# A change to a kernel

A Trainium2 kernel in raw Bass. Each change is traced through the code before it is run; then its result is given, and at the end why.

## The inputs

From the reference program:

~~~python
D_MODEL = 1024
BATCH = 1
SEQ = 256
DEPTH = 1
SB_WIDTH = D_MODEL // 2
SB_HEAD_DIM = 64
SB_HEADS = SB_WIDTH // SB_HEAD_DIM
SB_BLOCK = 128
HGRN_WIDTH = D_MODEL // 2
HGRN_HEAD_DIM = 128
HGRN_HEADS = HGRN_WIDTH // HGRN_HEAD_DIM
HGRN_CHUNK = 64
N_EXPERTS = 32
TOP_K = 4
D_FF = D_MODEL
SWIGLU_ALPHA = 1.702
SWIGLU_LIMIT = 7.0
EXPERT_BLOCK = 128
DEEPNORM_ALPHA = (2 * DEPTH) ** 0.25
DEEPNORM_BETA = (8 * DEPTH) ** -0.25
LN_EPS = 1e-5
RMS_EPS = 1e-6
IN_SPLITS = (SB_WIDTH, SB_WIDTH, SB_WIDTH, HGRN_WIDTH, HGRN_WIDTH, HGRN_WIDTH, HGRN_WIDTH, D_MODEL, D_MODEL)
IN_WIDTH = sum(IN_SPLITS)
GRID_W = 64
HEAD_DIM = 64
NA_HEADS = D_MODEL // 256
NA_WIDTH = NA_HEADS * HEAD_DIM
NA_KR_MAX = 8
NA_KC = 16
MLA_HEADS = D_MODEL // 128
MLA_NOPE = 64
MLA_ROPE = 32
MLA_V = 64
MLA_Q_RANK = 384
MLA_KV_RANK = 256
MLA_WIDTH = MLA_HEADS * MLA_V
ROPE_THETA = 10000.0
Q_BLOCK = 128
CONV_WIDTH = D_MODEL // 4
CONV_K = 3
D_MIX = NA_WIDTH + MLA_WIDTH + CONV_WIDTH
EPS = 1e-6
def setup_inputs(seed=0):
    out = dict(first_inputs(seed))
    for name, value in second_inputs(seed + 1).items():
        if name != "x":
            out[name + "_2"] = value
    return out
def setup_inputs(seed=0):
    import zlib
    import numpy as np
    out = dict(_drawn_inputs(seed))
    spreads = {}
    factors = {'hgrn_lb_logits': 8.0,
     'hgrn_norm_g': 6.514,
     'router_b': 6.779,
     'expert_b_up': 8.0,
     'expert_b_down': 8.0,
     'norm1_g_2': 3.602,
     'norm2_g_2': 3.8,
     'na_q_g_2': 8.0,
     'na_k_g_2': 8.0,
     'na_rpb_2': 8.0,
     'mla_q_a_g_2': 8.0,
     'mla_kv_a_g_2': 4.115,
     'mla_qn_g_2': 8.0,
     'mla_kn_g_2': 8.0,
     'mla_qr_g_2': 8.0,
     'mla_kr_g_2': 8.0,
     'conv_b_2': 64.0,
     'out_norm_g_2': 3.978}
    for name, (base, spread) in spreads.items():
        noise = np.random.default_rng([zlib.crc32(name.encode()), seed]).standard_normal(out[name].shape)
        drawn = base * np.exp(spread * noise) if base else spread * noise
        out[name] = __import__('jax').numpy.asarray(drawn.astype(out[name].dtype))
    for name, factor in factors.items():
        out[name] = (out[name] * factor).astype(out[name].dtype)
    return out
~~~

## The kernel

This version passes the check below. Parts that the changes do not touch are left out, as marked.

~~~python
from contextlib import ExitStack
import numpy as np
import concourse.bass as bass
from concourse import mybir
F32 = mybir.dt.float32
I32 = mybir.dt.int32
U32 = mybir.dt.uint32
R32 = mybir.dt.float32r
ALU = mybir.AluOpType
ACT = mybir.ActivationFunctionType
AX = mybir.AxisListType
P = 128
T = 256
TT = T // P
D = 1024
KD = D // P
CH = 256
# ... lines 18 to 26 left out
E = 32
# ... lines 28 to 32 left out
PER = 12
# ... lines 34 to 37 left out
PAIR = 2 * CHUNKS
# ... lines 39 to 42 left out
UP_CHUNKS = 4
NA = 4
# ... lines 45 to 67 left out
    def link(ins):
        c[1] += 1
        ins.then_inc(c[0], 1)
        eng.wait_ge(c[0], c[1])
# ... lines 72 to 74 left out
    def link(ins):
        c[0] += 1
        assert c[0] <= per
        ins.then_inc(sem, 1)
        eng.wait_ge(sem, base + c[0])
# ... lines 80 to 107 left out
SPLITS = [("in", i, half) for i in range(N_IN) for half in range(2)]
S_BRANCH = len(SPLITS)
SPLITS += [("branch", c, half) for c in (2, 3) for half in range(2)]
S_OUT = len(SPLITS)
# ... lines 112 to 151 left out
PROJ = (1, 2, 3, 4, 8, 9, 10, 11)
BLOCKS = (0, 2, 4, 6, 1, 3, 5, 7)
# ... lines 154 to 157 left out
L_OUT = 12
# ... lines 159 to 185 left out
def high_half(nc, k, act, n):
# ... lines 187 to 192 left out
    if n >= 4:
        act.wait_ge(k.half_used, n - 3)
# ... lines 195 to 207 left out
PASSES = ((0, 0), (0, 1), (1, 0))
# ... lines 209 to 215 left out
        last = nc.tensor.matmul(k.ps[g:g + 32, 7, :].rearrange("p (s n) -> p s n", s=2),
                                k.cwin[:, q, 31 - pair:63 - pair], w[:, :, q, :], start=(pair == 0 and q < 4),
                                stop=(pair == N_ADA - 1 and q >= 4), skip_group_check=True)
# ... lines 219 to 222 left out
        last = nc.tensor.matmul(k.ps[:, 6, m * 32:(m + 1) * 32], k.ada_acc[:, m * P:(m + 1) * P], k.pick[:, :],
                                start=True, stop=True)
    last.then_inc(k.ada_summed, 1)
def load_last(k, sp, lo, hi):
    for i in range(lo, min(hi, N_LAST)):
        src, kt, n = k.last[i]
        if i >= len(LATE):
            sp.wait_ge(k.last_used, i - len(LATE) + 1)
# ... lines 231 to 247 left out
def transpose_tokens(nc, k, out, x, first, n, wait=None):
# ... lines 249 to 262 left out
def first_mix(nc, k, a):
    sem = k.sem
    rows_in, consts, x_in2 = sem("rows_in"), sem("consts"), sem("x_in_2")
    xT_done, x_high, x_low, half_used, evac = sem("xT_done"), k.x_high, k.x_low, k.half_used, k.evac
# ... lines 267 to 269 left out
    o_done, o_copied, on_ready, turned = (sem(n) for n in ("hg_out", "hg_copied", "hg_normed", "hg_turned"))
# ... lines 271 to 276 left out
    small = k.small
    ss, root, rs = small[:, 0:8], small[:, 8:16], small[:, 16:24]
# ... lines 279 to 283 left out
    with k.ctx_block("first_mix") as blk:
# ... lines 285 to 331 left out
        def _(pe):
# ... lines 333 to 349 left out
            def z(g):
# ... lines 351 to 354 left out
                for b in range(2):
# ... lines 356 to 358 left out
                    last = nc.tensor.matmul(k.ps[:, bank, T:T + P], key[:, P:T], q[:, P:T], start=False, stop=False,
                                            skip_group_check=True)
                last.then_inc(z_done, 1)
            def keep_sums(g):
                pe.wait_ge(lk_ready, g + 1)
                for b in range(2):
                    bank, lk = pair[g % 2][b], k.lk[g % 2]
                    nc.tensor.matmul(k.ps[:, bank, 0:T], k.tri[:, :], lk[:, b, 0:T], start=False, stop=False,
                                     skip_group_check=True)
                    nc.tensor.matmul(k.ps[:, bank, P:T], k.ones[:, :], lk[:, b, T:T + P], start=False, stop=False,
                                     skip_group_check=True)
                    last = nc.tensor.matmul(k.ps[:, bank, T:T + P], k.tri[:, :], lk[:, b, T:T + P], start=False, stop=True,
                                            skip_group_check=True)
# ... lines 372 to 394 left out
            def first_half(half):
                w = [v[:, half, :].rearrange("p (q c) -> p q c", c=CH) for v in (k.whi1, k.wlo1)]
                xs = (k.xhi, k.xlo)
# ... lines 398 to 407 left out
                last.then_inc(half_used, 1)
            def chunk_half(i, half):
# ... lines 410 to 413 left out
                xs = (k.xhi, k.xlo)
# ... lines 415 to 425 left out
                last.then_inc(half_used, 1)
# ... lines 427 to 434 left out
            for i in range(N_IN):
                for half in range(2):
# ... lines 437 to 466 left out
                    if at == (20, 1):
                        pe.wait_ge(on_ready, 1)
                        pe.wait_ge(o_evac, 3)
                        transpose_tokens(nc, k, k.flat[:, 1536:2560], k.on, 0, HEADS).then_inc(turned, 1)
# ... lines 471 to 473 left out
        def _(act):
            def evacuate(i):
                act.wait_ge(half_used, 2 * i + 2)
# ... lines 477 to 498 left out
            def decays(h):
                act.wait_ge(diff, h + 1)
                nc.scalar.activation(k.X[h % 2], k.X[h % 2], ACT.Exp).then_inc(expd, 1)
            def logs(g):
# ... lines 503 to 506 left out
                nc.scalar.activation(el, el, ACT.Ln, bias=1.0).then_inc(l_ready, 1)
# ... lines 508 to 531 left out
            for i in range(N_IN):
# ... lines 533 to 548 left out
                if i == 18:
                    act.wait_ge(sums, 1)
                    nc.scalar.activation(root, ss, ACT.Sqrt, bias=k.eps[:, 1:2], scale=1.0 / P).then_inc(roots, 1)
# ... lines 552 to 560 left out
        def _(dve):
# ... lines 562 to 707 left out
            dve.wait_ge(turned, 1)
# ... lines 709 to 733 left out
def fill(nc, k, bank, moving, n):
    for _ in range(n):
        nc.tensor.matmul(k.ps[:, bank, 0:moving.shape[-1]], k.ident[:, :], moving, start=True, stop=True)
def branches(nc, k, a):
    sem = k.sem
    merged, out_done, h_ready, hT_last = (sem(n) for n in ("merged", "out_tile", "h_ready", "hT_last"))
    var, root, hT_done, hT_ready = k.ln_var, k.ln_root, k.turned, k.hT_ready
# ... lines 741 to 744 left out
    gates, m, hT, xs = k.gates, k.xT, k.hT1, (k.xhi, k.xlo)
    ms = [[v[:, 4:8, :], v[:, 0:4, :]] for v in xs]
    lg, m8, ix, ixf, one_hot, ex = k.lg, k.m8, k.ix, k.ixf, k.one_hot, k.ex
    bank = ((4, 5), (2, 3))
    with k.ctx_block("branches") as blk:
        @blk.sync
        def _(sp):
# ... lines 752 to 755 left out
            sp.wait_ge(k.w_low1, S_OUT)
# ... lines 757 to 763 left out
            for c in (1, 2):
                sp.wait_ge(k.w_low1, S_OUT + 4 * c)
# ... lines 766 to 770 left out
        def _(pe):
# ... lines 772 to 796 left out
            for c in (2, 3):
                for half in range(2):
# ... lines 799 to 806 left out
                    last.then_inc(k.half_used, 1)
# ... lines 808 to 818 left out
            for n in range(S_OUT, S_OUT + 4):
                pe.wait_ge(k.x_low, X_M + SPLITS[n][2])
                out_half(n, range(TT)).then_inc(k.half_used, 1)
# ... lines 822 to 849 left out
        def _(act):
# ... lines 851 to 857 left out
            act.dma_start(k.g1, a["ln1_g"][0:1, :].to_broadcast([P, D])).then_inc(k.ln_in, 16)
            act.dma_start(k.b1, a["ln1_b"][0:1, :].to_broadcast([P, D])).then_inc(k.ln_in, 16)
            act_copy(nc, xs[0][:, 0:4, :], k.hgT).then_inc(k.x_high, 1)
            for n in range(S_BRANCH, S_OUT):
                high_half(nc, k, act, n)
            for n, row in enumerate((GATE1, GATE2)):
                for m in range(KD):
                    ins = nc.scalar.activation(k.diag[n][:, m * P:(m + 1) * P], k.ident[:, :], ACT.Copy,
                                               scale=k.mod[:, row + m:row + m + 1])
# ... lines 867 to 873 left out
            for t in range(TT):
                act.wait_ge(var, t + 1)
                nc.scalar.activation(k.root[:, t:t + 1], k.mv[:, t, 1:2], ACT.Sqrt, bias=k.eps[:, 0:1]).then_inc(root, 1)
# ... lines 877 to 879 left out
            for t in range(TT):
                act.wait_ge(negmax, t + 1)
                nc.scalar.activation(ex[:, t, :], lg[:, t, :], ACT.Exp, bias=k.small[:, t:t + 1]).then_inc(expd, 1)
# ... lines 883 to 920 left out
        def _(dve):
# ... lines 922 to 933 left out
            for c in range(2):
                f = k.flat[:, 2048 + c * 1024:2048 + (c + 1) * 1024].rearrange("p (m t) -> p m t", t=T)
                g = gates[:, 8 + 4 * c:12 + 4 * c, :]
                dve.wait_ge(k.half_used, S_BRANCH + 2 * c + 2)
# ... lines 938 to 953 left out
            def normed(t):
                nc.vector.bn_aggr(k.mv[:, t, :], k.stats[:, t, :, :]).then_inc(var, 1)
                dve.wait_ge(var, t + 1)
                dve.wait_ge(root, t + 1)
# ... lines 958 to 964 left out
            def top(t):
# ... lines 966 to 968 left out
                nc.vector.tensor_scalar(k.small[:, t:t + 1], m8[:, t, 0:1], -1.0, None, ALU.mult).then_inc(negmax, 1)
# ... lines 970 to 974 left out
            dve.wait_ge(k.half_used, S_OUT + 4)
# ... lines 976 to 991 left out
            nc.vector.tensor_tensor(k.gate[:, :, :], ex[:, :, :], bc(k.small[:, 4:6], 2, E), ALU.mult).then_inc(gate_ready, 1)
# ... lines 993 to 1030 left out
def experts(nc, k, a):
# ... lines 1032 to 1040 left out
    up, down, turned, rows, seT = k.ps[:, 0:2, :], k.ps[:, 2, :], k.ps[:, 3:5, :], k.ps[:, 5:7, :], k.ps[:, 7, 0:T]
# ... lines 1042 to 1047 left out
    with k.ctx_block("experts") as blk:
        @blk.sync
        def _(sp):
            sp.dma_start(k.b_dn[:, :], a["expert_b_down"][0]).then_inc(k.bias_in, 16)
            extra = extra_rounds(sp)
            def refill(first, done, lo, hi):
                for i in range(lo, hi):
                    sp.wait_ge(used, done + 2 * (i - PLACES + 1))
# ... lines 1056 to 1067 left out
            done = extra * (E * PER)
            sp.wait_ge(used, done + place_free(EXTRA))
# ... lines 1070 to 1073 left out
            for i, slot in enumerate(LATE):
                src, kt, cols = k.last[i]
                sp.wait_ge(used, done + slot_free(slot))
                sp.dma_start(slot_last(k, i, kt, cols), src).then_inc(k.last_in[i], 16)
        @blk.tensor
        def _(pe):
# ... lines 1080 to 1089 left out
            def up_weights(r, turn, at, n, h):
                for q in range(KD):
                    if q % 2 == 0:
                        chunk = expert_arrived(k, pe, r, turn, at * PAIR + h * UP_CHUNKS + q // 2)
                    w = chunk[:, (q % 2) * 2048:(q % 2 + 1) * 2048]
                    for u in range(2):
                        for a2 in range(2):
                            c = a2 * 1024 + u * 512
                            last = nc.tensor.matmul(up[a2 * CAP:(a2 + 1) * CAP, u, :], k.xg[:, q, h * CAP:(h + 1) * CAP],
                                                    w[:, c:c + 512], start=(q == 0), stop=(q == KD - 1),
                                                    skip_group_check=True)
# ... lines 1101 to 1108 left out
            def down_weights(r, turn, at, n, h, halves=(0, 1)):
# ... lines 1110 to 1112 left out
                for j in (2 * v + w for v in halves for w in range(2)):
                    if j % 2 == 0:
                        chunk = expert_arrived(k, pe, r, turn, at * PAIR + 2 * UP_CHUNKS + 2 * h + j // 2)
                    w = chunk[:, (j % 2) * 2048:(j % 2 + 1) * 2048]
                    for kk in range(2):
                        m = 2 * j + kk
                        for a2 in range(2):
                            c = kk * D + a2 * 512
                            last = nc.tensor.matmul(down[a2 * CAP:(a2 + 1) * CAP, :], k.act[:, h, m % 4, m // 4, :],
                                                    w[:, c:c + 512], start=(m == 0), stop=(m == KF - 1),
                                                    skip_group_check=True)
# ... lines 1124 to 1195 left out
        def _(dve):
# ... lines 1197 to 1204 left out
            nc.vector.tensor_copy(k.rounds[:, :], k.small[:, 12:13]).then_inc(k.rounds_ready, 1)
# ... lines 1206 to 1253 left out
def second_mix(nc, k, a):
    sem = k.sem
    x_ready, rms_ready, xn_ready = (sem(n) for n in ("x2_ready", "x2_rms", "xn_ready"))
# ... lines 1257 to 1266 left out
    x2, xn, hT, acc = k.h, k.xn, k.hT2, k.acc
# ... lines 1268 to 1272 left out
    xs, ws = (k.xhi2, k.xlo2), (k.whi2, k.wlo2)
    def half_done(eng, n):
        if n % 2:
            eng.wait_ge(k.last_used, PROJ[n // 2] + 1)
        else:
            eng.wait_ge(k.half_used, S_OUT + 4 + n // 2 + 1)
    with k.ctx_block("second_mix") as blk:
# ... lines 1280 to 1283 left out
        def _(pe):
            def projection(i):
# ... lines 1286 to 1291 left out
                last.then_inc(k.last_used, 1)
            def half_projection(i, half):
# ... lines 1294 to 1300 left out
                for j in range(2):
                    for q in range(4):
                        for u, v in PASSES:
# ... lines 1304 to 1310 left out
                            last = nc.tensor.matmul(out, left, right, start=(j == kq == u == v == 0),
                                                    stop=(j == 1 and kq == KD - 1 and u == 1), skip_group_check=True)
                last.then_inc(k.last_used if half else k.half_used, 1)
# ... lines 1314 to 1327 left out
            fill(nc, k, 4, k.gB[:, 0, 0:512], 5)
            for t in range(TT):
                pe.wait_ge(xn_ready, t + 1)
                for m in range(KD):
                    last = nc.tensor.transpose(k.flat[:, 2048 + t * D + m * P:2048 + t * D + (m + 1) * P],
                                               xn[:, t, m * P:(m + 1) * P], k.ident[:, :])
                last.then_inc(xnT_done, 1)
            pe.wait_ge(bm_out, 2)
            fill(nc, k, 3, k.gB[:, 0, 0:512], 2)
# ... lines 1337 to 1345 left out
            for c in range(2):
# ... lines 1347 to 1351 left out
                last.then_inc(k.last_used, 1)
# ... lines 1353 to 1359 left out
            last.then_inc(k.last_used, 1)
# ... lines 1361 to 1414 left out
            for i in range(heads):
                if i + 2 < heads:
                    scores(i + 2)
                if i == heads - 1:
                    fill(nc, k, 7, k.gB[:, 0, 0:512], 1)
# ... lines 1420 to 1433 left out
            fill(nc, k, 0, k.gB[:, 0, 0:256], 1)
        @blk.scalar
        def _(act):
            link = chain(k, act, "act")
            def high(n):
                i, half = PROJ[n // 2], n % 2
# ... lines 1440 to 1446 left out
            link(nc.scalar.activation(k.root[:, :], k.eps[:, :], ACT.Sqrt))
            for t in range(TT):
                act.wait_ge(var_ready, t + 3)
                nc.scalar.activation(k.root[:, t:t + 1], k.mv[:, t, 1:2], ACT.Sqrt, bias=k.eps[:, 0:1])\
# ... lines 1451 to 1455 left out
            for t in range(TT):
                act.wait_ge(x_ready, t + 1)
                link(nc.scalar.activation(xn[:, t, :], x2[:, t, :], ACT.Square, accum_out=k.small[:, 2 + t:3 + t]))
                nc.scalar.activation(k.small[:, 4 + t:5 + t], k.small[:, 2 + t:3 + t], ACT.Sqrt, bias=k.eps[:, 1:2],
                                     scale=1.0 / D).then_inc(rms_ready, 1)
                high(t + 1)
            def square_roots(n, parts):
                act.wait_ge(sums, n + 1)
                for lo, hi, width in parts:
                    ins = nc.scalar.activation(k.sroot[:, lo:hi], ss[:, lo:hi], ACT.Sqrt, bias=k.eps[:, 1:2],
                                               scale=1.0 / width)
                ins.then_inc(roots, 1)
            for t in range(TT):
                act.wait_ge(xnT_done, t + 5)
                for m in range(4, KD):
                    at = 2048 + t * D + m * P
                    ins = nc.scalar.activation(hT[:, m, t * P:(t + 1) * P], k.flat[:, at:at + P], ACT.Identity,
                                               bias=k.mod[:, SHIFT1 + m:SHIFT1 + m + 1], scale=k.ada[:, m:m + 1])
                ins.then_inc(hT_ready, 1)
            def evacuate(i):
                act.wait_ge(k.last_used, i + 1)
# ... lines 1477 to 1486 left out
            for half in range(2):
                s = slice(4 * half, 4 * half + 4)
                act_copy(nc, xs[0][:, s, :], hT[:, s, :]).then_inc(k.x_high, 1)
# ... lines 1490 to 1503 left out
            for c in range(2):
                act.wait_ge(k.last_used, L_UQ + c + 1)
# ... lines 1506 to 1508 left out
            act.wait_ge(k.last_used, L_UKV + 1)
            for t in range(TT):
                act_copy(nc, kv[:, t, :], k.flat[:, 2048 + t * D:2048 + (t + 1) * D]).then_inc(q_evac, 1)
            high(10)
            square_roots(3, ((0, 16, 64), (16, 32, 32), (32, 48, 64)))
            def exps(i):
# ... lines 1515 to 1517 left out
                for t in range(TT):
                    src = k.sB[:, i % 2, t, :] if i < NA else k.ps[:, i % 3, t * T:(t + 1) * T]
                    ins = nc.scalar.activation(k.e[:, i % 2, t, :], src, ACT.Exp, bias=k.nmax[:, i, t:t + 1],
                                               scale=1.0 if i < NA else mscale, accum_out=k.den[:, i, t:t + 1])
# ... lines 1522 to 1535 left out
            nc.scalar.activation(k.k96T[0:96, :, :].rearrange("p h t -> p (h t)"), k.flat[0:96, 2048:4096], ACT.Copy,
                                 scale=k.cols[0:96, ROWS["k96"]:ROWS["k96"] + 1]).then_inc(kT_ready, 1)
# ... lines 1538 to 1541 left out
            nc.scalar.activation(k.q96T[0:96, :, :].rearrange("p h t -> p (h t)"), k.flat[0:96, 2048:4096], ACT.Copy,
                                 scale=k.cols[0:96, ROWS["q96"]:ROWS["q96"] + 1]).then_inc(qT_ready, 1)
# ... lines 1544 to 1554 left out
        def _(pool):
# ... lines 1556 to 1559 left out
            for half in range(2):
                v = k.bm[half * GW:(half + 1) * GW, :, :, :].rearrange("p t h (j w) -> p (t h j) w", w=GW)
                left, right = v[:, :, 0:GW - KC], v[:, :, KC:GW]
                link(nc.gpsimd.affine_select(out=left, in_=left, compare_op=ALU.is_ge, fill=BIG, base=KC // 2,
                                             pattern=[[0, TT * NA * 4], [1, GW - KC]], channel_multiplier=-1))
                ins = nc.gpsimd.affine_select(out=right, in_=right, compare_op=ALU.is_ge, fill=BIG,
# ... lines 1566 to 1588 left out
        def _(dve):
# ... lines 1590 to 1597 left out
            for t in range(TT):
                dve.wait_ge(root_ready, t + 3)
                link(nc.vector.reciprocal(k.rstd[:, t:t + 1], k.root[:, t:t + 1]))
# ... lines 1601 to 1605 left out
            for t in range(TT):
                dve.wait_ge(rms_ready, t + 1)
                link(nc.vector.reciprocal(k.small[:, t:t + 1], k.small[:, 4 + t:5 + t]))
                nc.vector.tensor_scalar(xn[:, t, :], x2[:, t, :], k.small[:, t:t + 1], None, ALU.mult).then_inc(xn_ready, 1)
            for t in range(TT):
                dve.wait_ge(xnT_done, t + 5)
                for m in range(4):
                    at = 2048 + t * D + m * P
# ... lines 1614 to 1621 left out
            def reciprocal(n, lo, hi):
                dve.wait_ge(roots, n + 1)
                link(nc.vector.reciprocal(rs[:, lo:hi], k.sroot[:, lo:hi]))
            def low(n):
                i, half = PROJ[n // 2], n % 2
                cols = k.last[i][2]
                at = slice(4 * half * cols, 4 * (half + 1) * cols)
# ... lines 1629 to 1631 left out
            for half in range(2):
                s = slice(4 * half, 4 * half + 4)
                dve.wait_ge(k.x_high, X_H2 + half)
                nc.vector.tensor_tensor(xs[1][:, s, :], hT[:, s, :], xs[0][:, s, :].bitcast(F32), ALU.subtract)\
# ... lines 1636 to 1643 left out
            for lo, hi, at in parts:
                ins = nc.vector.tensor_reduce(ss[:, at:at + TT], sq[:, :, lo:hi], AX.X, ALU.add)
            ins.then_inc(sums, 1)
            low(7)
            reciprocal(1, 16, 22)
# ... lines 1649 to 1667 left out
            for t in range(TT):
                ins = nc.vector.tensor_reduce(ss[:, t * 8:(t + 1) * 8], sq[:, t, 0:512].rearrange("p (g n) -> p g n", n=64),
                                              AX.X, ALU.add)
            ins.then_inc(sums, 1)
            reciprocal(2, 0, 16)
# ... lines 1673 to 1680 left out
            for t in range(TT):
                v = sq[:, t, 0:768].rearrange("p (h n) -> p h n", n=96)
                nc.vector.tensor_reduce(ss[:, t * 8:(t + 1) * 8], v[:, :, 0:64], AX.X, ALU.add)
                ins = nc.vector.tensor_reduce(ss[:, 16 + t * 8:16 + (t + 1) * 8], v[:, :, 64:96], AX.X, ALU.add)
# ... lines 1685 to 1690 left out
            for t in range(TT):
                ins = nc.vector.tensor_reduce(ss[:, 32 + t * 8:32 + (t + 1) * 8],
                                              sq[:, t, 768:1280].rearrange("p (h n) -> p h n", n=64), AX.X, ALU.add)
# ... lines 1694 to 1696 left out
            reciprocal(3, 0, 48)
# ... lines 1698 to 1733 left out
            def maxima(i):
# ... lines 1735 to 1741 left out
                link(nc.vector.tensor_reduce(k.small[:, 0:TT], src, AX.X, ALU.max))
                nc.vector.tensor_scalar(k.nmax[:, i, :], k.small[:, 0:TT], -1.0 if i < NA else -mscale, None, ALU.mult)\
                    .then_inc(m_ready, 1)
            def out(i):
                dve.wait_ge(o_done, i + 1)
                link(nc.vector.reciprocal(k.rden[:, i, :], k.den[:, i, :]))
# ... lines 1748 to 1766 left out
def split_matmul(nc, out, stationary, moving, start, stop):
    for n, (i, j) in enumerate(PASSES):
        last = nc.tensor.matmul(out, stationary[i], moving[j], start=start and n == 0, stop=stop and n == 2)
    return last
def mix_sums(nc, k, link, lo, hi):
    v, sq = (x[:, :, :].rearrange("p t (g n) -> p t g n", n=64)[:, :, lo:hi] for x in (k.mixed, k.mixsq))
    link(nc.vector.tensor_tensor(sq, v, v, ALU.mult))
    for t in range(TT):
        last = nc.vector.tensor_reduce(k.ss[:, t * 16 + lo:t * 16 + hi], sq[:, t], AX.X, ALU.add)
    return last
def output(nc, k, a, y):
    sem = k.sem
    mn, mt, xs = (sem(n) for n in ("mix_normed", "mix_turned", "x3_added"))
    rroot, xn_ready, xt = sem("x3_rms"), sem("x3_normed"), sem("x3_turned")
    w_high, w_low, h_high, h_low, m_high, m_low = (sem(n) for n in (
        "w_high", "w_low", "h_high", "h_low", "mlp_high", "mlp_low"))
    half_high, half_low = sem("gu_half_high"), sem("gu_half_low")
    x3_sq, x3_sum, mlp_done = sem("x3_squares"), sem("x3_sum"), sem("mlp_done")
    g_sum = sem("gate_sum")
# ... lines 1786 to 1791 stand in the diff
            load_last(k, sp, L_OUT + len(LATE), N_LAST)
            for half in range(2):
                for t in range(TT):
                    sp.wait_ge(y_ready, half * 2 + t + 1)
                    sp.dma_start(y[0, t * P:(t + 1) * P, half * 512:(half + 1) * 512],
                                 xn[:, t, half * 512:(half + 1) * 512]).then_inc(stored, 16)
            sp.wait_ge(stored, 64)
        @blk.tensor
        def _(pe):
            def chunk(i):
                pe.wait_ge(w_high, i - L_OUT + 1)
# ... lines 1803 to 1810 stand in the diff
                                                  k.ident[:, :])
                        if t == TT - 1 and m % 2:
# ... lines 1813 to 1832 stand in the diff
                    if parted:
                        pe.wait_ge(half_low, 1)
                        w = [v[1][:, :].rearrange("p (k n) -> p k n", k=KD) for v in (k.whi, k.wlo)]
                    else:
                        w = chunk(L_GU + 2 * c + half)
                    if half == 0 and c >= 2:
                        pe.wait_ge(a_ready, c - 1)
                    for i, q in enumerate(range(KD) if parted else BLOCKS):
                        if parted and i == 4:
                            pe.wait_ge(w_low, L_GU + 1 - L_OUT + 1)
                        if c == half == 0:
                            pe.wait_ge(h_low, KD + i + 1)
                        for j in range(2):
                            out = k.ps[:, 4 * ((c + 1) % 2) + 2 * half + j, :]
                            s = slice(j * P, (j + 1) * P)
                            nc.tensor.matmul(out, w[0][:, q, s], k.hh[:, q, :, :].rearrange("p v t -> p (v t)"),
                                             start=(i == 0), stop=False, skip_group_check=True)
                            last = nc.tensor.matmul(out[:, 0:T], w[1][:, q, s], k.hhi[:, q, :], start=False,
                                                    stop=(i == KD - 1), skip_group_check=True)
                    last.then_inc(k.last_used, 1)
            pe.wait_ge(a_ready, F2 // CH - 1)
            for c in range(KF2 // 2):
                w = chunk(L_DOWN + c)
# ... lines 1856 to 1868 left out
                if not final:
                    last.then_inc(k.last_used, 1)
        @blk.scalar
        def _(act):
            def high_w(i):
                last_arrived(k, act, i)
                if i - L_OUT >= 2:
                    act.wait_ge(k.last_used, i - 1)
                act_copy(nc, k.whi[i % 2][:, :], k.ring[:, LATE[i % len(LATE)], :]).then_inc(w_high, 1)
            def high_part(i, part, done):
                s = slice(part * 1024, (part + 1) * 1024)
                last_arrived(k, act, i)
                act.wait_ge(k.last_used, i - 1)
                act_copy(nc, k.whi[i % 2][:, s], k.ring[:, LATE[i % len(LATE)], s]).then_inc(done, 1)
            def high_m(c):
                act.wait_ge(a_ready, c + 1)
                if c >= 2:
                    act.wait_ge(k.last_used, L_DOWN + c - 1)
                act_copy(nc, k.mhi[:, c % 2], k.mlp[:, 2 * c:2 * c + 2, :]).then_inc(m_high, 1)
            link = chain(k, act, "act")
            link(nc.scalar.activation(k.root[:, :], k.eps[:, :], ACT.Sqrt))
            act.wait_ge(k.sums, 5)
            nc.scalar.activation(k.sroot[:, 0:32], k.ss[:, 0:32], ACT.Sqrt, bias=k.eps[:, 1:2], scale=1.0 / 64)\
                .then_inc(k.roots, 1)
            high_w(L_OUT)
            high_w(L_OUT + 1)
            for i, m in enumerate(BLOCKS):
                act.wait_ge(mt, m // 2 + 1)
                if i >= 4:
# ... lines 1898 to 1915 stand in the diff
                if i >= 4:
                    act.wait_ge(h_low, KD + i - 3)
                own = i % 2 == 1
                ins = nc.scalar.activation((hT if own else k.hhi)[:, m, :], k.flat[:, m * T:(m + 1) * T], ACT.Identity,
                                           bias=k.mod[:, SHIFT2 + m:SHIFT2 + m + 1], scale=k.ada[:, KD + m:KD + m + 1])
                if own:
                    link(ins)
                    ins = act_copy(nc, k.hhi[:, m, :], hT[:, m, :])
                ins.then_inc(h_high, 1)
            high_part(L_GU + 1, 1, w_high)
            for c in range(F2 // CH):
                high_w(L_GU + 2 * c + 2)
                act.wait_ge(g_sum, c + 1)
                nc.scalar.activation(k.sB[:, c % 2, :, :].rearrange("p t n -> p (t n)"), k.gsum[:, c % 2, :],
                                     ACT.Sigmoid).then_inc(sig, 1)
                high_w(L_GU + 2 * c + 3)
                if c in (3, 4):
                    high_m(c - 3)
            for c in range(2, KF2 // 2):
                high_w(L_DOWN + c)
                high_m(c)
        @blk.vector
        def _(dve):
            link = chain(k, dve, "dve")
            def low_w(i):
                dve.wait_ge(w_high, i - L_OUT + 1)
                nc.vector.tensor_tensor(k.wlo[i % 2][:, :], k.ring[:, LATE[i % len(LATE)], :],
                                        k.whi[i % 2][:, :].bitcast(F32), ALU.subtract).then_inc(w_low, 1)
            def low_part(i, part, high, count, done):
                s = slice(part * 1024, (part + 1) * 1024)
                dve.wait_ge(high, count)
                nc.vector.tensor_tensor(k.wlo[i % 2][:, s], k.ring[:, LATE[i % len(LATE)], s],
                                        k.whi[i % 2][:, s].bitcast(F32), ALU.subtract).then_inc(done, 1)
            def low_m(c):
                dve.wait_ge(m_high, c + 1)
                nc.vector.tensor_tensor(k.mlo[:, c % 2], k.mlp[:, 2 * c:2 * c + 2, :], k.mhi[:, c % 2].bitcast(F32),
                                        ALU.subtract).then_inc(m_low, 1)
            mix_sums(nc, k, link, 8, 12).then_inc(k.sums, 1)
            dve.wait_ge(k.roots, 5)
            link(nc.vector.reciprocal(k.srs[:, 0:32], k.sroot[:, 0:32]))
            for t in range(TT):
                v = g[:, t * 16:(t + 1) * 16, :]
                nc.vector.tensor_tensor(v, v, bc(k.srs[:, t * 16:(t + 1) * 16], 2, 64), ALU.mult).then_inc(mn, 1)
            low_w(L_OUT)
            for i, m in enumerate(BLOCKS):
                dve.wait_ge(h_high, i + 1)
                nc.vector.scalar_tensor_tensor(out=k.hlo[:, m, :], in0=k.flat[:, m * T:(m + 1) * T],
                                               scalar=k.cols[:, ROWS["onorm"] + m:ROWS["onorm"] + m + 1],
# ... lines 1964 to 1983 stand in the diff
                dve.wait_ge(h_high, KD + i + 1)
                if i % 2 == 0:
                    link(nc.vector.tensor_scalar(hT[:, m, :], k.flat[:, m * T:(m + 1) * T], k.ada[:, KD + m:KD + m + 1],
                                                 k.mod[:, SHIFT2 + m:SHIFT2 + m + 1], ALU.mult, ALU.add))
                nc.vector.tensor_tensor(k.hlo[:, m, :], hT[:, m, :], k.hhi[:, m, :].bitcast(F32), ALU.subtract)\
                    .then_inc(h_low, 1)
            low_part(L_GU + 1, 1, w_high, L_GU + 1 - L_OUT + 1, w_low)
            def added(out, c, half):
                v = k.ps[:, 4 * ((c + 1) % 2) + 2 * half:4 * ((c + 1) % 2) + 2 * half + 2, :]
                return nc.vector.tensor_reduce(out.rearrange("p (j t) -> p j t", j=2),
                                               v.rearrange("p j (v t) -> p j t v", v=2), AX.X, ALU.add)
            for c in range(F2 // CH):
                low_w(L_GU + 2 * c + 2)
                dve.wait_ge(k.last_used, L_GU + 2 * c + 1)
                added(k.gsum[:, c % 2, :], c, 0).then_inc(g_sum, 1)
                low_w(L_GU + 2 * c + 3)
                s = k.sB[:, c % 2, :, :].rearrange("p t n -> p (t n)")
                dve.wait_ge(sig, c + 1)
                link(nc.vector.tensor_tensor(s, s, k.gsum[:, c % 2, :], ALU.mult))
                dve.wait_ge(k.last_used, L_GU + 2 * c + 2)
# ... lines 2004 to 2008 left out
            for c in range(2, KF2 // 2):
                low_w(L_DOWN + c)
                low_m(c)
            for half in range(2):
                s = slice(half * 512, (half + 1) * 512)
                for t in range(TT):
                    dve.wait_ge(mlp_done, 2 * half + t + 1)
                    link(nc.vector.tensor_tensor(xn[:, t, s], k.ps[:, 2 * half + t, :], k.gB[:, 1, s], ALU.mult))
                    nc.vector.tensor_tensor(xn[:, t, s], xn[:, t, s], x[:, t, s], ALU.add).then_inc(y_ready, 1)
def program(nc, a, y):
    with ExitStack() as whole:
        k = Kit()
        k.sem = lambda name: whole.enter_context(nc.semaphore(name))
# ... lines 2022 to 2024 left out
        k.ps = whole.enter_context(nc.psum_tensor("ps", [P, 8, 512], F32))
# ... lines 2026 to 2031 left out
        k.eps = sb("eps", [P, 2])
# ... lines 2033 to 2035 left out
        k.small = sb("small", [P, 64])
        k.h = sb("h", [P, TT, D])
        k.wide = sb("x_xT_xn", [P, 3 * TT * D])
        k.x, k.xn = (k.wide[:, n * TT * D:(n + 1) * TT * D].rearrange("p (t n) -> p t n", t=TT) for n in (0, 2))
        k.xT = k.wide[:, TT * D:2 * TT * D].rearrange("p (k t) -> p k t", t=T)
        k.gB = k.x
# ... lines 2042 to 2047 left out
        k.root, k.rstd = sb("root", [P, TT]), sb("rstd", [P, TT])
# ... lines 2049 to 2056 left out
        k.w_high1, k.half_used, k.x_high, k.x_low = (k.sem(n) for n in ("w_high1", "half_used", "x_high", "x_low"))
# ... lines 2058 to 2061 left out
        k.last_used = k.sem("last_used")
# ... lines 2063 to 2068 left out
        k.evac, k.ln_var, k.ln_root, k.turned, k.hT_ready, k.sums, k.roots = (k.sem(n) for n in (
# ... lines 2070 to 2072 left out
        k.first, k.last = first_chunks(a), last_chunks(a)
# ... lines 2074 to 2078 left out
        with ExitStack() as early:
            k.tmp = lambda name, shape, dt=F32: early.enter_context(nc.sbuf_tensor(name, shape, dt))
            k.sbv, k.hgv = (k.xn[:, n, :].rearrange("p (t n) -> p t n", t=TT) for n in range(2))
# ... lines 2082 to 2087 left out
            k.X = [v.rearrange("p a b -> p (a b)").rearrange("p (l t) -> p l t", t=T) for v in (k.xT[:, :, :], k.x[:, :, :])]
# ... lines 2089 to 2109 left out
            k.ada_acc, k.cwin, k.pick = k.tmp("ada_acc", [P, 2 * CH]), k.tmp("cwin", [P, KD, 63]), k.tmp("pick", [P, E])
# ... lines 2111 to 2136 left out
            k.bm_raw = k.xn[:, :, :].rearrange("p t n -> p (t n)")[:, 0:NA * BM_W].rearrange("p (h n) -> p h n", h=NA)
# ... lines 2138 to 2151 left out
        with ExitStack() as late:
# ... lines 2153 to 2158 left out
            k.acc = ht("acc", [P, TT, D])
            k.g2, k.b2 = (k.xT[:, 4 * n:4 * n + 4, :].rearrange("p k t -> p (k t)") for n in range(2))
            k.late_loads = [(k.g2[:, :], a["ln2_g"][0:1, :].to_broadcast([P, D])),
                            (k.b2[:, :], a["ln2_b"][0:1, :].to_broadcast([P, D]))]
            with ExitStack() as middle:
# ... lines 2164 to 2166 left out
                k.xg, k.y = md("xg", [P, KD, 2 * CAP]), md("y", [P, D])
                k.hrow = md("hrow", [P, D])
# ... lines 2169 to 2190 left out
            k.kv, k.mixed, k.q96T = k.acc, k.xn, view(1024, 2048, NM)
            k.ckT, k.qm, k.k96 = view(0, 1280, 5), view(1280, 1536, TT), view(2816, 1536, TT)
            k.sB, k.pt, k.e = (view(n, 1024).rearrange("p (b t n) -> p b t n", b=2, t=TT) for n in (0, 3072, 7168))
            k.mixsq = view(4096, 2 * D, TT)
# ... lines 2195 to 2198 left out
            k.whi, k.wlo = ([lt(f"{n}{b}", [P, SLOT], R32) for b in range(2)] for n in ("w_hi", "w_lo"))
            k.hh = lt("h_halves", [P, KD, 2, T], R32)
            k.hhi, k.hlo = k.hh[:, :, 0, :], k.hh[:, :, 1, :]
# ... lines 2202 to 2204 left out
def kernel(**inputs):
# ... lines 2206 to 2213 left out
    y = nc.dram_tensor("out_y", (1, T, D), F32, kind="ExternalOutput").ap()
    program(nc, aps, y)
    return run_bass_kernel_spmd(nc, [arrays], core_ids=[0]).results[0]["out_y"]
~~~

## The check

Each version is built for the chip and then run in the instruction-level simulator with its race detector on. The run must end, and the outputs must be finite and agree with the reference within bounds. A version can fail by a data race, a semaphore race, a deadlock, NaN or inf, wrong values, a read of memory that it has not written, or a refusal by the build. The simulator fills memory that was never written with NaN and refuses most reads of bytes that still belong to an earlier tile.

## Change 1, to the kernel above

~~~diff
--- before.py
+++ after.py
@@ -1786,6 +1786,8 @@
     sig, a_ready, stored, y_ready = sem("gate_sigmoid"), sem("mlp_ready"), sem("stored"), sem("y_out")
     x, xn, mixed, hT = k.h, k.xn, k.mixed, k.hraw
     g = mixed[:, :, :].rearrange("p t (g n) -> p (t g) n", n=64)
+    def out_bank(c, t):
+        return k.ps[:, 4 if (c, t) == (3, 1) else 4 + c, :]
     with k.ctx_block("output") as blk:
         @blk.sync
         def _(sp):
@@ -1803,8 +1805,10 @@
                 pe.wait_ge(w_low, i - L_OUT + 1)
                 _, kt, n = k.last[i]
                 return [v[:, 0:kt * n].rearrange("p (k n) -> p k n", k=kt) for v in (k.whi[i % 2], k.wlo[i % 2])]
-            def turned(x, ready, done):
+            def turned(x, ready, done, fills=0):
                 for t in range(TT):
+                    if t:
+                        fill(nc, k, 5, k.gB[:, 0, 0:512], fills)
                     pe.wait_ge(ready, t + 1)
                     for m in range(KD):
                         ins = nc.tensor.transpose(k.flat[:, m * T + t * P:m * T + (t + 1) * P], x[:, t, m * P:(m + 1) * P],
@@ -1813,20 +1817,37 @@
                             ins.then_inc(done, 1)
             fill(nc, k, 4, k.gB[:, 0, 0:512], 3)
             turned(mixed, mn, mt)
-            for c in range(4):
+            def out_product(c, w, t, q, u, v, first):
+                return nc.tensor.matmul(out_bank(c, t)[:, t * CH:(t + 1) * CH], (k.hhi, k.hlo)[u][:, q, t * P:(t + 1) * P],
+                                        w[v][:, q, :], start=first, stop=False, skip_group_check=True)
+            w = [v[:, :].rearrange("p (k n) -> p k n", k=KD) for v in (k.whi[L_OUT % 2], k.wlo[L_OUT % 2])]
+            pe.wait_ge(w_high, 1)
+            for u, v in ((0, 0), (0, 1), (1, 0)):
+                if v:
+                    pe.wait_ge(w_low, 1)
+                for i, q in enumerate(BLOCKS):
+                    if (u, v) == (0, 0):
+                        pe.wait_ge(h_high, i + 1)
+                    if u:
+                        pe.wait_ge(h_low, i + 1)
+                    for t in range(TT):
+                        last = out_product(0, w, t, q, u, v, i == t == u == v == 0)
+            last.then_inc(k.last_used, 1)
+            for c in (1, 2):
                 w = chunk(L_OUT + c)
                 for i, q in enumerate(BLOCKS):
-                    if c == 0:
-                        pe.wait_ge(h_low, i + 1)
                     for t in range(TT):
                         for u, v in PASSES:
-                            last = nc.tensor.matmul(k.ps[:, 4 + c, t * CH:(t + 1) * CH],
-                                                    (k.hhi, k.hlo)[u][:, q, t * P:(t + 1) * P], w[v][:, q, :],
-                                                    start=(i == t == u == v == 0), stop=(i == KD - 1 and t == 1 and u == 1),
-                                                    skip_group_check=True)
+                            last = out_product(c, w, t, q, u, v, i == t == u == v == 0)
                 last.then_inc(k.last_used, 1)
-            fill(nc, k, 0, k.gB[:, 0, 0:512], 4)
-            turned(xn, xn_ready, xt)
+            w = chunk(L_OUT + 3)
+            pe.wait_ge(xs, 2)
+            for t in range(TT):
+                for i, q in enumerate(BLOCKS):
+                    for u, v in PASSES:
+                        last = out_product(3, w, t, q, u, v, i == u == v == 0)
+                last.then_inc(k.half_used if t == 0 else k.last_used, 1)
+            turned(xn, xn_ready, xt, 2)
             for c in range(F2 // CH):
                 for half in range(2):
                     parted = c == 0 and half == 1
@@ -1898,18 +1919,21 @@
                     act.wait_ge(h_low, 0 + i - 3)
                 nc.scalar.activation(k.hhi[:, m, :], k.flat[:, m * T:(m + 1) * T], ACT.Copy,
                                      scale=k.cols[:, ROWS["onorm"] + m:ROWS["onorm"] + m + 1]).then_inc(h_high, 1)
-            for c in range(4):
+            def squared(c, t):
+                s = slice(c * CH, (c + 1) * CH)
+                return nc.scalar.activation(xn[:, t, s], x[:, t, s], ACT.Square,
+                                            accum_out=k.small[:, 8 + 4 * t + c:9 + 4 * t + c])
+            for c in range(3):
                 act.wait_ge(xs, c + 1)
-                s = slice(c * CH, (c + 1) * CH)
                 for t in range(TT):
-                    ins = nc.scalar.activation(xn[:, t, s], x[:, t, s], ACT.Square,
-                                               accum_out=k.small[:, 8 + 2 * c + t:9 + 2 * c + t])
-                if c < 3:
-                    high_w(L_OUT + 2 + c)
-            ins.then_inc(x3_sq, 1)
-            act.wait_ge(x3_sum, 1)
-            nc.scalar.activation(k.root[:, :], k.small[:, 2:4], ACT.Sqrt, bias=k.eps[:, 1:2], scale=1.0 / D)\
-                .then_inc(rroot, 1)
+                    squared(c, t)
+                high_w(L_OUT + 2 + c)
+            for t in range(TT):
+                act.wait_ge(xs, t + 4)
+                squared(3, t).then_inc(x3_sq, 1)
+                act.wait_ge(x3_sum, t + 1)
+                nc.scalar.activation(k.root[:, t:t + 1], k.small[:, 2 + t:3 + t], ACT.Sqrt, bias=k.eps[:, 1:2], scale=1.0 / D)\
+                    .then_inc(rroot, 1)
             high_part(L_GU + 1, 0, half_high)
             for i, m in enumerate(BLOCKS):
                 act.wait_ge(xt, m // 2 + 1)
@@ -1964,20 +1988,26 @@
                                                in1=k.hhi[:, m, :].bitcast(F32), op0=ALU.mult, op1=ALU.subtract)\
                     .then_inc(h_low, 1)
             low_w(L_OUT + 1)
-            for c in range(4):
+            for c in range(3):
                 dve.wait_ge(k.last_used, L_OUT + c + 1)
                 s = slice(c * CH, (c + 1) * CH)
                 link(nc.vector.tensor_tensor(xn[:, :, s], k.ps[:, 4 + c, :].rearrange("p (t n) -> p t n", t=TT),
                                              bc(k.gB[:, 0, s], 1, TT), ALU.mult))
                 nc.vector.tensor_tensor(x[:, :, s], x[:, :, s], xn[:, :, s], ALU.add).then_inc(xs, 1)
-                if c < 3:
-                    low_w(L_OUT + 2 + c)
-            dve.wait_ge(x3_sq, 1)
-            nc.vector.tensor_reduce(k.small[:, 2:4], k.small[:, 8:16].rearrange("p (c t) -> p t c", t=TT), AX.X, ALU.add)\
-                .then_inc(x3_sum, 1)
-            dve.wait_ge(rroot, 1)
-            link(nc.vector.reciprocal(k.small[:, 0:2], k.root[:, :]))
-            for t in range(TT):
+                low_w(L_OUT + 2 + c)
+            s = slice(3 * CH, 4 * CH)
+            for t in range(TT):
+                if t == 0:
+                    dve.wait_ge(k.half_used, S_OUT + 4 + len(PROJ) + 1)
+                else:
+                    dve.wait_ge(k.last_used, L_OUT + 4)
+                link(nc.vector.tensor_tensor(xn[:, t, s], out_bank(3, t)[:, t * CH:(t + 1) * CH], k.gB[:, 0, s], ALU.mult))
+                nc.vector.tensor_tensor(x[:, t, s], x[:, t, s], xn[:, t, s], ALU.add).then_inc(xs, 1)
+                dve.wait_ge(x3_sq, t + 1)
+                nc.vector.tensor_reduce(k.small[:, 2 + t:3 + t], k.small[:, 8 + 4 * t:12 + 4 * t], AX.X, ALU.add)\
+                    .then_inc(x3_sum, 1)
+                dve.wait_ge(rroot, t + 1)
+                link(nc.vector.reciprocal(k.small[:, t:t + 1], k.root[:, t:t + 1]))
                 nc.vector.tensor_scalar(xn[:, t, :], x[:, t, :], k.small[:, t:t + 1], None, ALU.mult).then_inc(xn_ready, 1)
             low_part(L_GU + 1, 0, half_high, 1, half_low)
             for i, m in enumerate(BLOCKS):
~~~

### Trace

1. The diff, hunk by hunk.
 - Hunk 1: adds `out_bank(c, t)`, giving PSUM banks 4, 5, 6, then 7 for (3,0) and 4 for (3,1).
 - Hunk 2: `turned` gains `fills`, which are dummy matmuls into bank 5 ahead of the t=1 transposes.
 - Hunk 3: the first output chunk is reordered pass by pass with `w_high`, `w_low`, `h_high` and `h_low` waits. Chunks 1 and 2 keep their shape. Chunk 3 is split by t, waits `xs` 2, and increments `half_used` then `last_used`. The fill of bank 0 is removed and no matmul sets `stop`.
 - Hunk 4: ScalarE squares go to `small[8+4t+c]`; the last chunk and the root run per t, with `x3_sq`, `x3_sum` and `rroot` reaching 2.
 - Hunk 5: VectorE runs three whole chunks, then chunk 3 per t, with `xs` reaching 5.

2. Banks of `out_bank`. Chunk 0 puts t=0 in columns 0:256 and t=1 in 256:512 of bank 4. Chunk 3 puts t=0 in bank 7 columns 0:256 and t=1 in bank 4 columns 256:512. VectorE reads through the same function with `t * CH:(t + 1) * CH`. Its whole-chunk read uses `k.ps[:, 4 + c, :]` for c of 0 to 2, which agrees.

3. Accumulation flags. In chunk 0 `first` is `i == t == u == v == 0`, so one matmul clears bank 4. The first t=1 matmul finds clear bits and overwrites, as the Trainium skill's PSUM page describes for disjoint columns. In chunk 3 `first` is `i == u == v == 0` for each t: t=0 clears bank 7 and t=1 clears bank 4, where nothing else is still accumulating. Each of the two sums gets 8×3 = 24 matmuls, with one start.

4. Does the absent `stop` matter? That page says `last_mm` acts like no flag. For the checker, every call carries `skip_group_check=True`. The gate matmuls write all 512 columns with `stop=False` and set `stop` only on `out[:, 0:T]`, yet `added` reads columns T:2T too. Columns that no matmul with `stop` writes are thus already read in the version that passes.

5. Chunk 0 operands. `high_w(L_OUT)` brings `w_high` to 1, and `low_w(L_OUT)` brings `w_low` to 1 before VectorE enters its `hlo` loop. Pass (0,0) at i=0 reads `hhi` block 0 after `h_high` 1, at i=4 block 1 after 5, and at i=7 block 7 after 8. ScalarE writes in the same `BLOCKS` order. Pass (0,1) needs `wlo[0]`, guarded by `if v`. Pass (1,0) reads `hlo` after `h_low` i+1 and `whi`, already seen. No operand is read early.

6. Can the earlier start of chunk 0 collide? PE now writes bank 4 while ScalarE and VectorE read `flat` columns 0:2048. Those sit in banks 0 to 3, so the banks differ. Transposes of `mixed` were issued earlier, and PE matmuls complete in program order.

7. Weight slots. `last_used` enters at 12, since the old wait for chunk 0 was `L_OUT + c + 1` = 13. Chunks 0, 1 and 2 bring it to 13, 14, 15; chunk 3 raises it to 16 only at t=1. `high_w(14)` waits 13, `high_w(15)` waits 14, `high_w(16)` waits 15, and `high_part(17, 0)` waits 16. So `whi[1]` is not overwritten while chunk 3 still reads it at t=1. VectorE's `wlo` writes follow `w_high` or `half_high`.

8. The `half_used` count. `half_done` uses `S_OUT + 4 + n // 2 + 1` for even n; for the largest even half, n=14, that would give S_OUT+12. Each of the eight `PROJ` entries increments `half_used` once, for half 0. The new increment makes S_OUT+13, and the wait is `S_OUT + 4 + len(PROJ) + 1` = S_OUT+13. All printed increments are PE's, so no other increment meets the wait. The call sites of `half_projection` are left out, but the printed `half_done` fixes the count.

9. Bank 4 reuse. `pe.wait_ge(xs, 2)` follows VectorE's multiply and add for c=0 and c=1: the multiply is linked before the add that increments `xs`. Bank 4's read (c=0) and bank 5's read (c=1) are both finished. Bank 7 has no pending reader. While VectorE reads bank 7 for t=0, PE writes bank 4; while VectorE may still read bank 6 for c=2, PE writes bank 7. No bank is shared.

10. Fills in bank 5. On the second `turned`, after the t=0 transposes, two fills write bank 5. VectorE may then be reading bank 4 for t=1, a different bank. Bank 5's last reader closed at step 9. The gate matmul for c=0, j=1 later overwrites bank 5 with `start=(i == 0)`. The first call has `fills=0` and issues nothing. `gB[:, 0]` is only read here.

11. Transposes of `xn` into banks 0 to 3. Prior readers are ScalarE's and VectorE's `flat` reads. PE has waited `h_low` up to 8 in pass (1,0), and each `h_low` comes after that block's `h_high`. All are finished. At t=0 only columns m*T to m*T+127 are written, and readers wait `xt`, incremented only at t=1. The removed bank-0 fill carried no wait.

12. Gate banks. c=0, half 0 writes banks 4 and 5 after `h_low` 9. VectorE produces that after its reads of banks 7 and 4, so bank 4 (3,1) is safe. Half 1 uses banks 6 and 7, later still.

13. ScalarE and VectorE handshakes. VectorE c=0: waits 13, raises `xs` to 1, then `low_w(14)` waits `w_high` 3. ScalarE: waits `xs` 1, squares, `high_w(14)` on `last_used` 13. The middle trip is the same with 14. For c=2 VectorE waits 15, which needs chunk 14's halves from the c=0 trip. PE's chunk 3 needs `w_high` 4, `w_low` 4 and `xs` 2, all available before VectorE needs chunk 3.
 Then t=0: `xs` 4, ScalarE `x3_sq` 1, VectorE `x3_sum` 1, ScalarE `rroot` 1, VectorE `xn_ready` 1. For t=1: `xs` 5, then 2, 2, 2, 2. PE's t=1 matmuls wait for none of these. No cycle appears.

14. Does `x3_sq` 1 also cover the squares of c=0..2? They write `small[8..10]` and `xn` columns 0:768 for t=0. `low_w(16)` on VectorE waits `w_high` 5, an increment by a ScalarE copy issued after those squares on the strict FIFO queue. The engine-attached increment of `squared(3, t)` is later again. The old code had the same dependence on one final increment. For t=1 the c=3 square itself carries `x3_sq` 2.

15. Columns of `small`. 8+4t+c runs 8..11 for t=0 and 12..15 for t=1; the reduction reads `8 + 4 * t:12 + 4 * t`, four values into one. Its output 2+t is read by ScalarE after `x3_sum` t+1. `root[:, t]` is read after `rroot` t+1. The reciprocal to `small[:, t]` is linked before the scale. Concurrent writes touch other columns. Matched.

16. `xn` and `x`. Per t, the multiply into `xn[:, t, s]` is linked, and the add raises `xs`. ScalarE then overwrites `xn[:, t, s]`, and VectorE's scale follows `rroot`. PE reads `xn[:, 0]` while VectorE writes `xn[:, 1]`, disjoint. `x[:, t, :]` from VectorE's own adds is covered by the round trip through ScalarE. `mixed` shares `xn`, but its transposes precede `last_used` 13.

17. Legality. The new multiply has one PSUM input and one SBUF input, each [128, 256], into SBUF. The matmul output is 256 columns in one bank. The fill is 512 fp32, exactly one bank. No buffer is added.

18. Weighing. No fault survives. The riskiest new access is the chunk 3, t=1 write into bank 4, closed by `pe.wait_ge(xs, 2)` on the write side and by `dve.wait_ge(k.last_used, L_OUT + 4)` on the read side. Next is the `half_used` count, closed by `half_done`. The residual doubt is that count's unseen call sites. The forecast is a pass.

Verdict before the run: it passes the check (chance of passing: 90 in 100).

### Result

The version passed the check.

## Why change 1 passed

A near version failed with a data race:

~~~text
PsumBankConflict: PSUM bank conflict (core 0): DVE READ(ps) and the earlier PE WRITE(ps) both use PSUM bank 7, partitions 0-31, and nothing orders them: the earlier instruction is PE instruction #4695 and engine DVE is only synchronized with PE instructions through #4671.
Prior Instruction I-6601 :  PE Matmult out=[dt.float32@ps_set+3840:[[4096, 128], [1, 256]]] in=[dt.float32r@w_hi1_set+1792:[[2048, 128], [1, 256]], dt.float32r@h_halves_set+3968:[[4096, 128], [1, 128]]] start_tensor_calc=False stop_tensor_calc=False tile_size=(128, 128) tile_position=(0, 0)  update:S[last_used]++1
[cut]
~~~

From that version to this one:

~~~diff
--- before.py
+++ after.py
@@ -1787,4 +1787,6 @@
     x, xn, mixed, hT = k.h, k.xn, k.mixed, k.hraw
     g = mixed[:, :, :].rearrange("p t (g n) -> p (t g) n", n=64)
+    def out_bank(c, t):
+        return k.ps[:, 4 if (c, t) == (3, 1) else 4 + c, :]
     with k.ctx_block("output") as blk:
         @blk.sync
@@ -1807,5 +1809,5 @@
                 for t in range(TT):
                     if t:
-                        fill(nc, k, 4, k.gB[:, 0, 0:512], fills)
+                        fill(nc, k, 5, k.gB[:, 0, 0:512], fills)
                     pe.wait_ge(ready, t + 1)
                     for m in range(KD):
@@ -1817,5 +1819,5 @@
             turned(mixed, mn, mt)
             def out_product(c, w, t, q, u, v, first):
-                return nc.tensor.matmul(k.ps[:, 4 + c, t * CH:(t + 1) * CH], (k.hhi, k.hlo)[u][:, q, t * P:(t + 1) * P],
+                return nc.tensor.matmul(out_bank(c, t)[:, t * CH:(t + 1) * CH], (k.hhi, k.hlo)[u][:, q, t * P:(t + 1) * P],
                                         w[v][:, q, :], start=first, stop=False, skip_group_check=True)
             w = [v[:, :].rearrange("p (k n) -> p k n", k=KD) for v in (k.whi[L_OUT % 2], k.wlo[L_OUT % 2])]
@@ -1840,8 +1842,9 @@
                 last.then_inc(k.last_used, 1)
             w = chunk(L_OUT + 3)
+            pe.wait_ge(xs, 2)
             for t in range(TT):
                 for i, q in enumerate(BLOCKS):
                     for u, v in PASSES:
-                        last = out_product(3, w, t, q, u, v, i == t == u == v == 0)
+                        last = out_product(3, w, t, q, u, v, i == u == v == 0)
                 last.then_inc(k.half_used if t == 0 else k.last_used, 1)
             turned(xn, xn_ready, xt, 2)
@@ -1999,5 +2002,5 @@
                 else:
                     dve.wait_ge(k.last_used, L_OUT + 4)
-                link(nc.vector.tensor_tensor(xn[:, t, s], k.ps[:, 7, t * CH:(t + 1) * CH], k.gB[:, 0, s], ALU.mult))
+                link(nc.vector.tensor_tensor(xn[:, t, s], out_bank(3, t)[:, t * CH:(t + 1) * CH], k.gB[:, 0, s], ALU.mult))
                 nc.vector.tensor_tensor(x[:, t, s], x[:, t, s], xn[:, t, s], ALU.add).then_inc(xs, 1)
                 dve.wait_ge(x3_sq, t + 1)
~~~

The two token halves of chunk 3 are handed over separately. VectorE starts on t=0 after `half_used`, while PE still runs the 24 matmuls of t=1.

The near version kept both halves in bank 7. Its message shows this. The PE output starts at element 3840 = 7×512 + 256, which is the t=1 half. DVE is synchronized through #4671 and the prior write is #4695, 24 later, carrying `last_used`. The DVE read is the t=0 one: the t=1 read waits for the `last_used` increment that #4695 carries, and #4671 is the last matmul of t=0, which carries `half_used`. Its columns differ from the write's, yet the bank is the same. The deciding rule is that bank conflicts count per bank and partition quadrant, not per address. It comes from the message and from the Trainium skill's PSUM page.

`out_bank` now sends (3,1) to bank 4, and VectorE reads through the same function. Moving there comes with three more things, all present:
- `pe.wait_ge(xs, 2)` comes after the chunk 0 read of bank 4 is done, as the `w_low` 4 that `chunk(L_OUT + 3)` waits for just before already does; both also close bank 5.
- `first` without `t` lets t=1 clear bank 4's old bits, so it does not add to chunk 0's sum.
- The dummy fills before the t=1 transposes go to bank 5, because VectorE may then be reading bank 4.

The version passed in the simulator; a chip run is not run.

The trace in hindsight. The forecast was right. Step 9 decided it: "While VectorE reads bank 7 for t=0, PE writes bank 4", with `pe.wait_ge(xs, 2)` closing the earlier readers of banks 4 and 5. Step 3 closed the clearing of bank 4, and step 10 the fills in bank 5.

Recounted: 24 matmuls per half, `last_used` 13 to 16, `half_used` up to S_OUT+12 and then S_OUT+13, and `xs` up to 5 all agree with the code.

Step 8 left the call sites of `half_projection` open. The pass settles that the wait at S_OUT+13 is met and raises no race. Step 4's doubt about the missing `stop` is settled for the checker as well.

To carry over. When a PSUM result is split so that one half is read while the matmuls of the other still run, check that the halves lie in different banks (or quadrants), not merely different columns. For the bank borrowed, check the wait on its last reader, the start flag that clears its bits, and any dummy matmuls aimed at it.
